# A change to a kernel

A Trainium2 kernel in raw Bass. Each change is traced through the code before it is run; then its result is given, and at the end why.

## The inputs

From the reference program:

~~~python
D_MODEL = 1024
BATCH = 1
SEQ = 256
DEPTH = 2
HEAD_DIM = 64
MOBA_HEADS = D_MODEL // (2 * HEAD_DIM)
MOBA_BLOCK = 256
MOBA_TOPK = 3
NSA_HEADS = D_MODEL // (2 * HEAD_DIM)
NSA_KV_GROUPS = 2
NSA_HEADS_PER_GROUP = NSA_HEADS // NSA_KV_GROUPS
NSA_CMP_BLOCK = 32
NSA_CMP_STRIDE = 16
NSA_CMP_HIDDEN = 256
NSA_SLC_BLOCK = 64
NSA_TOPN = 16
NSA_WINDOW = 512
NSA_FORCE_SCORE = 1e6
FOX_HEADS = D_MODEL // HEAD_DIM
D_FF = 4 * D_MODEL
REL_BUCKETS = 32
REL_MAX_DISTANCE = 1024
QUERY_BLOCK = 128
SEQ_ALIGN = MOBA_BLOCK
RMS_EPS = 1e-5
NEG_INF = -1e30
MOBA_W = MOBA_HEADS * HEAD_DIM
NSA_W = NSA_HEADS * HEAD_DIM
NSA_KV_W = NSA_KV_GROUPS * HEAD_DIM
EVEN_SPLITS = (MOBA_W, MOBA_W, MOBA_W, NSA_W) + (NSA_KV_W,) * 6 + (3 * NSA_HEADS,)
EVEN_IN = sum(EVEN_SPLITS)
FOX_W = FOX_HEADS * HEAD_DIM
ODD_SPLITS = (FOX_W, FOX_W, FOX_W, FOX_HEADS)
ODD_IN = sum(ODD_SPLITS)
N_BIAS_HEADS = MOBA_HEADS + NSA_HEADS
DEPTH_2 = 1
D_MIX = D_MODEL
D_POOL = D_MIX // 2
Q_BLOCK = 128
def setup_inputs(seed=0):
    out = dict(first_inputs(seed))
    for name, value in second_inputs(seed + 1).items():
        if name != "x":
            out[name + "_2"] = value
    return out
def setup_inputs(seed=0):
    import zlib
    import numpy as np
    out = dict(_drawn_inputs(seed))
    spreads = {}
    factors = {'mix_norm': 5.207,
     'cmp_pos_k': 8.0,
     'final_norm': 2.842,
     'b_ada_2': 2.908,
     'g_ffn1_2': 7.293,
     'g_mix_2': 4.866,
     'pool_scale_2': 6.509,
     'g_ffn2_2': 7.564}
    for name, (base, spread) in spreads.items():
        noise = np.random.default_rng([zlib.crc32(name.encode()), seed]).standard_normal(out[name].shape)
        drawn = base * np.exp(spread * noise) if base else spread * noise
        out[name] = jnp.asarray(drawn.astype(out[name].dtype))
    for name, factor in factors.items():
        out[name] = (out[name] * factor).astype(out[name].dtype)
    return out
~~~

## The kernel

This version passes the check below. Parts that the changes do not touch are left out, as marked.

~~~python
# ... lines 1 to 4 stand in the diff
F32 = mybir.dt.float32
F32R = mybir.dt.float32r
ALU = mybir.AluOpType
ACT = mybir.ActivationFunctionType
AX_X = mybir.AxisListType.X
P = 128
T = 256
TT = T // P
D = 1024
KT = D // P
HD = 64
HEADS = 8
# ... lines 17 to 20 left out
N_CMP = 15
V1W = 792
BIG = 1e30
SW = 384
REL = 2 * P + T - 1
# ... lines 26 to 35 left out
ADA_PIECE = 512
ADA_W = 9 * D
COLS = {}
N_COLS = 0
for _name, _n in [("cmp_w2", 256), ("mix0", 8), ("mlp0", 8), ("mix1", 8), ("mlp1", 8), ("gf1", 8), ("gmix", 8), ("gf2", 8),
                  ("pool_scale", 4), ("pos", 32), ("c", 8), ("row_ok", 2),
                  ("w_pool", 512), ("w_forget", 128), ("ident", 128)]:
    COLS[_name] = N_COLS
    N_COLS += _n
PAIR = 3 * HD
NSA_V = 4 * PAIR
# ... lines 47 to 53 stand in the diff
        base = [-(-nc.sbuf_base // 64) * 64]
        def place(name, shape, dt=F32, at=None):
            size = -(-int(np.prod(shape[1:])) * 4 // 64) * 64
            if at is None:
                at = base[0]
                base[0] += size
            t = nc.alloc_sbuf_tensor_at(name, list(shape), dt, offset=at)
            return t
        def sem(name):
            return ctx.enter_context(nc.semaphore(name))
        raw = place("raw", [P, RING, UNIT])
# ... lines 65 to 87 left out
        acc_ada = place("acc_ada", [P, ADA_W])
# ... lines 89 to 92 left out
        fmask = place("fmask", [P, T])
        par_at = base[0]
        par = place("par", [P, N_COLS])
        cmp_bias = place("cmp_bias", [P, 16, 16], at=fmask_at)
        kc = place("kc", [P, 2, 2, 16], F32R)
        vcmp = place("vcmp", [16, 2, HD], at=V_at + 4 * VW["even"] * 4)
# ... lines 99 to 104 left out
        inv_gates = place("inv_gates", [P, TT, 24])
        gates_e = place("gates_e", [P, TT, 24], at=probT_lo_at + 512)
        stat = place("stat", [P, 16, 2])
        modc = place("modc", [P, 9 * KT])
        gainc = place("gainc", [P, 3 * KT])
        silu_c = place("silu_c", [P, KT])
        wf_hi = place("wf_hi", [P, KT, 16], F32R, at=probT_lo_at)
        wf_lo = place("wf_lo", [P, KT, 16], F32R, at=probT_lo_at + KT * 16 * 4)
        fz = place("fz", [16, 4, T], at=tok_at)
        cum = place("cum", [16, T], at=tok_at + 4 * T * 4)
        cum_r = place("cum_r", [112, T], F32R, at=par_at + COLS["cmp_w2"] * 4)
        pick_r = place("pick_r", [112, 2, 16], F32R, at=gates_at)
# ... lines 117 to 128 stand in the diff
        prob = work[:, 2 * SW:6 * SW].rearrange("p (b c) -> p b c", b=4)
        hid_act = work[:, 0:1536].rearrange("p (b c) -> p b c", b=3)
        hid_f = work[:, 1536:2048]
        shifted = work[:, 0:1024].rearrange("p (b c) -> p b c", b=2)
        pair = work[:, 0:1024].rearrange("p (v g t) -> p v g t", v=2, g=2)
        blk = work[:, 1024:1984].rearrange("p (v j n) -> p v j n", v=2, j=16)
        hid30 = place("hid30", [30, 2, 256], at=qkv_at + (8 + 6) * 2 * T * 4)
        pcT = [place(f"pcT{c}", [16, 2, T], at=at_) for c, at_ in enumerate((
            qkv_at + (8 + 6) * 2 * T * 4, qkv_at + (8 + 7) * 2 * T * 4, qkv_at + (16 * 2 + 6) * T * 4,
            V_at + 4 * VW["even"] * 4 + 2 * HD * 4))]
        assert 4 * VW["even"] + 2 * HD + 2 * T <= 3 * TT * D
        pc = cmp_bias
        def pc_(name, n, k=0):
            return par[:, COLS[name] + k:COLS[name] + k + n]
        ident = pc_("ident", P)
        cw2 = pc_("cmp_w2", 256).rearrange("p (v t d) -> p v t d", v=2, t=2)
# ... lines 145 to 155 stand in the diff
        probsT_hi = sem("probsT_hi")
        raw_landed = [sem(f"raw_landed{i}") for i in range(RING)]
        hi_ready = sem("hi_ready")
        lo_ready = sem("lo_ready")
        unit_used = sem("unit_used")
        feat_taken = sem("feat_taken")
        values_taken = sem("values_taken")
        hid_ready = sem("hid_ready")
        h_ready = sem("h_ready")
        sumsq = sem("sumsq")
        mean_ready = sem("mean_ready")
        root_ready = sem("root_ready")
        sums_done = sem("sums_done")
        rows_scaled = sem("rows_scaled")
        bank_turned = sem("bank_turned")
        act_high = sem("act_high")
        act_split = sem("act_split")
        dve_step = sem("dve_step")
        act_step = sem("act_step")
        pool_step = sem("pool_step")
        rel_rows = sem("rel_rows")
# ... lines 177 to 184 stand in the diff
        hidc_ready = sem("hidc_ready")
        ckv_done = sem("ckv_done")
        ckv_taken = sem("ckv_taken")
        cscores = sem("cscores")
        cshifted = sem("cshifted")
        cprobs = sem("cprobs")
        cscaled = sem("cscaled")
        cprobsT = sem("cprobsT")
        cprobsT_sb = sem("cprobsT_sb")
        gates_exp = sem("gates_exp")
        scores_done = sem("scores_done")
# ... lines 196 to 212 left out
        mod_done = sem("mod_done")
        mod_taken = sem("mod_taken")
        gate_done = sem("gate_done")
        gate_taken = sem("gate_taken")
        gain_ready = sem("gain_ready")
        dil_landed = sem("dil_landed")
        row_landed = sem("row_landed")
        pooled_done = sem("pooled_done")
        pooled_taken = sem("pooled_taken")
        out_ready = sem("out_ready")
        out_stored = sem("out_stored")
# ... lines 224 to 229 stand in the diff
            at = (part * TT + t) * VW[kind] + c0
            return bass.AP(V_all, at, [list(V_all[:, 0:1].ap[0])] + [list(c) for c in counts])
        def value_moves(kind):
            moves = []
            for t in range(TT):
                if kind != "dil":
                    moves.append((t, 2 * t, 512, 0, [[PAIR, 4], [2 * HD, 2], [1, HD]], "p (a b c) -> p a b c", dict(b=2, c=HD)))
                if kind == "even":
                    moves.append((t, 2 * t + 1, 256, NSA_V + HD, [[2 * HD, 4], [1, HD]], "p (a c) -> p a c", dict(c=HD)))
                else:
                    moves.append((t, 2 * t + 1, 512, 0 if kind == "dil" else 4 * PAIR, [[PAIR, 4], [2 * HD, 2], [1, HD]],
# ... lines 241 to 256 stand in the diff
        SCALE_LAG, TURN_LAG, ROUND_LAG, PV_LAG = 1, 3, 4, 5
        TURN = {n: 4 * i for i, n in enumerate(
            ["mix0", "even_out", "mlp0", "mix1", "fox_out", "mlp1", "gf1", "gmix", "dil_out", "gf2"])}
        BANK = {"mix0": 0, "mlp0": 4, "mix1": 8, "mlp1": 12, "gf1": 16, "gmix": 20, "pooled": 24, "gf2": 26}
        NORM = {n: 2 * i for i, n in enumerate(
            ["mix0", "mlp0", "mix1", "mlp1", "final", "gf1", "gmix", "gf2", "last"])}
        EPS = {n: (1e-5 if n in ("mix0", "mlp0", "mix1", "mlp1", "final") else 1e-6) for n in NORM}
        SUMS = {n: 3 * i for i, n in enumerate(["out_even", "mlp0", "out_fox", "mlp1", "glu0", "out_dil", "glu1"])}
        feat_before = {}
        n = 0
        for name, k in (("qk_moba", 4), ("q_nsa", 4), ("mlp0", FF1), ("qk_fox", 8), ("mlp1", FF1),
# ... lines 268 to 272 left out
        V_PHASE = {"even": "v_even", "fox": "v_fox", "dil": "uv_dil"}
        V_BEFORE = {"even": 0, "fox": 4, "dil": 8}
# ... lines 275 to 277 left out
        def _(sp):
            for t in range(TT):
                sp.dma_start(h[:, t, :], x[t * P:(t + 1) * P, :]).then_inc(x_landed[t], 16)
            sp.dma_start(par[:, :], cols[:, :]).then_inc(par_landed, 16)
            for u in range(RING):
                sp.dma_start(raw[:, u, :], stream[u]).then_inc(raw_landed[u], 16)
            with sp.Fori(1, N_UNITS // RING) as i:
                for s in range(RING):
                    sp.wait_ge(lo_ready, i * RING + (s - RING + 1))
                    sp.dma_start(raw[:, s, :], stream[i * RING + s]).then_inc(raw_landed[s], 16)
            for u in range(N_UNITS - N_UNITS % RING, N_UNITS):
                sp.wait_ge(lo_ready, u - RING + 1)
                sp.dma_start(raw[:, u % RING, :], stream[u]).then_inc(raw_landed[u % RING], 16)
            for t in range(TT):
                sp.wait_ge(out_ready, t + 1)
                sp.dma_start(out[t * P:(t + 1) * P, :], tok[:, t, :]).then_inc(out_stored, 16)
            sp.wait_ge(out_stored, 16 * TT)
        @block.gpsimd
        def _(pool):
            pool.memset(ones[:, :], 1.0).then_inc(pool_step, 1)
            pool.wait_ge(pool_step, 1)
# ... lines 299 to 308 stand in the diff
            n_ada = ADA_W // ADA_PIECE * KT
            for nb in range(ADA_W // ADA_PIECE):
                c0 = ADA_W - ADA_PIECE * (nb + 1)
                if c0 == 4 * D - ADA_PIECE:
                    pool.wait_ge(logits_ready, EVEN[1])
                    pool.memset(acc_ada[:, 0:4 * D], 0.0).then_inc(pool_step, 1)
                    pool.wait_ge(pool_step, 4)
                    pool.dma_start(acc_ada[0:1, 0:4 * D], b_ada[:, 0:4 * D]).then_inc(bada_landed, 16)
                    pool.wait_ge(bada_landed, 32)
                for k in range(KT):
                    v = KT * nb + k
# ... lines 320 to 324 left out
                    acc = acc_ada[:, c0:c0 + ADA_PIECE]
                    pool.tensor_tensor(acc, acc, part, ALU.add).then_inc(ada_step, 1)
                    pool.wait_ge(ada_step, 2 * v + 2)
                    if v + 2 < n_ada:
                        pool.dma_start(ada_raw[:, s, :], ada[v + 2]).then_inc(ada_landed[s], 16)
        @block.scalar
        def _(act):
            steps = [0]
            def chain(ins):
                steps[0] += 1
                ins.then_inc(act_step, 1)
                act.wait_ge(act_step, steps[0])
# ... lines 337 to 363 left out
            def turn(name, gain, shift=None):
                n, m = BANK[name], TURN[name]
                for c in range(4):
# ... lines 367 to 369 left out
                    for k in range(2):
                        kt = 2 * c + k
                        src = ps[4 + c][:, k * T:(k + 1) * T]
                        if shift is None:
                            ins = nc.scalar.activation(a_hi[:, kt, :], src, ACT.Identity,
                                                       scale=gain[:, kt:kt + 1])
                        else:
                            ins = nc.scalar.activation(shifted[:, c % 2, k * T:(k + 1) * T], src, ACT.Identity,
                                                       bias=shift[:, kt:kt + 1], scale=gain[:, kt:kt + 1])
                    ins.then_inc(act_high, 1)
            def outputs(n_heads, pooled=False):
                act.wait_ge(pv_done, n_heads)
                for c in range(4):
                    src = pooled_y[:, c, :] if pooled and c < 2 else ps[c][:, :]
                    nc.scalar.activation(a_hi[:, 2 * c:2 * c + 2, :], src, ACT.Copy).then_inc(act_high, 1)
            def stack(j, tile, scale, keys):
                for b in range(2):
                    src = ps[4 + j % 4][64 * b:64 * b + 64, :].rearrange("p (a b) -> p a b", a=2)
                    two = k_two if keys else q_two
                    for half in ((b, 1 - b) if keys else (b,)):
                        ins = nc.scalar.activation(two[64 * half:64 * half + 64, tile:tile + 2, b, :], src, ACT.Copy, scale=scale)
# ... lines 391 to 399 left out
            def values(kind):
                last = FIRST[V_PHASE[kind]] + 4
                advance(last + 2)
                for t, bank, w, c0, counts, form, sizes in value_moves(kind):
                    act.wait_ge(unit_used, last)
                    nc.scalar.activation(v_cols(kind, 0, t, c0, counts), ps[bank][:, 0:w].rearrange(form, **sizes),
                                         ACT.Copy).then_inc(val_hi, 1)
            def take_gate(j, banks):
                v = 3 * j + ADA_GATE
                for n in range(2):
                    act.wait_ge(gate_done, 2 * j + n + 1)
                    nc.scalar.activation(acc_ada[:, v * D + 512 * n:v * D + 512 * n + 512], ps[banks[n]][:, :],
                                         ACT.Copy, scale=(1.0 if j == 1 else 0.5)).then_inc(gate_taken, 1)
            def soft(first, last, between=None):
                for i in range(first, last + ROUND_LAG):
# ... lines 415 to 420 left out
                    if i < last:
# ... lines 422 to 425 left out
                        for t, lo, hi in ((1, 0, 256), (0, 256, 384)):
                            kk = k + 8 * t
                            ins = nc.scalar.activation(prob[:, i % 4, lo:hi], logit[:, i % 2, lo:hi], ACT.Exp, scale=-1.0,
                                                       bias=low[:, kk:kk + 1], accum_out=den[:, kk:kk + 1])
# ... lines 430 to 447 left out
            def glu(name):
# ... lines 449 to 467 left out
                        if i is None:
                            advance(a + k + 1)
                        else:
                            round_in_loop(i, 6, a + k)
                n_loop = (FF2 - 1) // 2 - (1 if last else 0)
                with act.Fori(0, n_loop) as i:
                    block_(i, 0)
                    block_(i, 1)
                sent[0] = u0 + 2 + 6 * n_loop + 2
                if last:
                    block_(None, 2 * n_loop)
# ... lines 479 to 501 stand in the diff
                act.wait_ge(unit_used, u0 + j + 1)
                stack(j, 4 + 2 * (j % 2), -0.125 if j < 2 else 1.0, j == 2)
            advance(u0 + 3 + RING)
            act.wait_ge(unit_used, u0 + 4)
            for v in range(2):
                for g in range(2):
                    src = ps[7][64 * g:64 * g + 64, v * T:(v + 1) * T]
                    nc.scalar.activation(pair[0:64, v, g, :], src, ACT.Copy)
                    ins = nc.scalar.activation(pair[64:128, v, g, 0:T - 1], src[:, 1:T], ACT.Copy)
            ins.then_inc(feat_taken, 1)
# ... lines 512 to 539 left out
            act.dma_start(fmask[:, :], fox_mask).then_inc(mask_landed, 16)
# ... lines 541 to 548 left out
            def forget():
                act.wait_ge(fz_taken, 1)
                chain(nc.scalar.activation(fz[:, 2, :], fz[:, 1, :], ACT.Exp))
                nc.scalar.activation(fz[:, 3, :], fz[:, 2, :], ACT.Ln, bias=1.0).then_inc(fz_exp, 1)
# ... lines 553 to 567 left out
            act.dma_start(dil_b, dil_bias).then_inc(dil_landed, 16)
            act.dma_start(poolm, pool_mat).then_inc(dil_landed, 16)
# ... lines 570 to 580 left out
            values("dil")
# ... lines 582 to 604 left out
        def _(dve):
            steps = [0]
            def chain(ins):
                steps[0] += 1
                ins.then_inc(dve_step, 1)
                dve.wait_ge(dve_step, steps[0])
# ... lines 611 to 619 left out
            def norm(name, sums=None, gate=None, gain=None, dst=None, done=None):
# ... lines 621 to 647 left out
                def scale(t):
# ... lines 649 to 653 left out
                    else:
                        nc.vector.scalar_tensor_tensor(out=dst[:, t, :], in0=h[:, t, :], scalar=y, in1=gain,
# ... lines 656 to 666 left out
            def turn(name, gain=None):
                n = TURN[name]
                for c in range(4):
                    dve.wait_ge(act_high, n + c + 1)
                    if gain is None:
                        src, tiles = shifted[:, c % 2, :].rearrange("p (a b) -> p a b", a=2), slice(2 * c, 2 * c + 2)
                        chain(nc.vector.tensor_copy(a_hi[:, tiles, :], src))
                        ins = nc.vector.tensor_tensor(a_lo[:, tiles, :], src, a_hi[:, tiles, :].bitcast(F32), ALU.subtract)
# ... lines 675 to 680 left out
            def outputs(name, pooled=False):
                n = TURN[name]
                for c in range(4):
                    dve.wait_ge(act_high, n + c + 1)
                    src = pooled_y[:, c, :] if pooled and c < 2 else ps[c][:, :]
                    nc.vector.tensor_tensor(a_lo[:, 2 * c:2 * c + 2, :], src.rearrange("p (a b) -> p a b", a=2),
                                            a_hi[:, 2 * c:2 * c + 2, :].bitcast(F32), ALU.subtract).then_inc(act_split, 1)
            def stack(j, tile, scale, keys):
                for b in range(2):
                    rows_ = slice(64 * b, 64 * b + 64)
                    src = ps[4 + j % 4][rows_, :].rearrange("p (a b) -> p a b", a=2)
                    hi = (k_two if keys else q_two)[rows_, tile:tile + 2, b, :]
                    dst = k_lo[rows_, tile:tile + 2, :] if keys else q_two[64 * (1 - b):64 * (1 - b) + 64, tile:tile + 2, b, :]
                    ins = nc.vector.scalar_tensor_tensor(out=dst, in0=src, scalar=scale, in1=hi.bitcast(F32),
# ... lines 695 to 705 left out
            def values(kind):
# ... lines 707 to 709 left out
                for part in range(2):
                    for t in range(TT):
                        nc.vector.memset(v_cols(kind, part, t, HD, [[PAIR, 8 if kind == "fox" else 4], [1, HD]]).bitcast(F32), 0.0)
                        if kind == "even":
                            nc.vector.memset(v_cols(kind, part, t, NSA_V, [[2 * HD, 5], [1, HD]]).bitcast(F32), 0.0)
                for k, (t, bank, w, c0, counts, form, sizes) in enumerate(value_moves(kind)):
                    dve.wait_ge(val_hi, V_BEFORE[kind] + k + 1)
                    nc.vector.tensor_tensor(v_cols(kind, 1, t, c0, counts), ps[bank][:, 0:w].rearrange(form, **sizes),
                                            v_cols(kind, 0, t, c0, counts).bitcast(F32), ALU.subtract).then_inc(values_taken, 1)
            def heads_(first, last, between=None):
                for i in range(first, last + ROUND_LAG):
                    if i < last:
                        k, bias = heads[i][0], heads[i][5]
                        dve.wait_ge(scores_done, i + 1)
                        if i >= 2:
                            dve.wait_ge(probs_ready, i - 1)
# ... lines 726 to 732 stand in the diff
                    if first <= j < last:
                        k, gate = heads[j][0], heads[j][6]
                        w, d = wgt[:, k:k + 9:8], den[:, k:k + 9:8]
                        dve.wait_ge(probs_ready, j + 1)
                        if gate is None:
                            nc.vector.reciprocal(w, d).then_inc(weight_ready, 1)
                        else:
                            chain(nc.vector.tensor_tensor(w, gate, d, ALU.mult))
                            nc.vector.reciprocal(w, w).then_inc(weight_ready, 1)
                    m = i - ROUND_LAG
                    if m >= first:
# ... lines 744 to 746 left out
                    if first <= j < last:
                        dve.wait_ge(weight_ready, j + 1)
                        for t, lo, hi in ((1, 0, 256), (0, 256, 384)):
                            kk = heads[j][0] + 8 * t
                            p_ = prob[:, j % 4, lo:hi]
# ... lines 752 to 762 left out
            def mlp(name):
# ... lines 764 to 766 left out
                def hidden(slot, f, x):
# ... lines 768 to 770 left out
                    src = hid_act[:, slot, :]
                    nc.vector.tensor_tensor(hid_f, src, src, ALU.mult).then_inc(hid_ready, 1)
# ... lines 773 to 810 left out
                        take_rest(i * 6 + (a + 3), (a + 3) % RING)
                        take_rest(i * 6 + (a + 4), (a + 4) % RING)
                n_loop = (FF2 - 1) // 2 - (1 if last else 0)
                with dve.Fori(0, n_loop) as i:
                    block_(i, 0)
                    block_(i, 1)
                sent[0] = u0 + 2 + 6 * n_loop + 2
                if last:
                    block_(None, 2 * n_loop)
                    block_(None, 2 * n_loop + 1)
            nc.vector.memset(kc[:, :, :, 15:16].bitcast(F32), 0.0)
# ... lines 822 to 832 stand in the diff
                advance(FIRST["q_nsa"] + j + RING)
                dve.wait_ge(feat_hi, f_hi["q_nsa"] + j + 1)
# ... lines 835 to 840 stand in the diff
                    src = bass.AP(work, v * 512 + g * T, [list(pair[:, v, g, :].ap[0]), [2, 16], [16, 15]])
                    dst = blk[:, v, :, 15 * g:15 * g + 15]
                    chain(nc.vector.tensor_tensor(dst, src, pos.unsqueeze(2).to_broadcast([P, 16, 15]), ALU.add))
                chain(nc.vector.tensor_copy(blk_hi[:, v], blk[:, v]))
                nc.vector.tensor_tensor(blk_lo[:, v], blk[:, v], blk_hi[:, v].bitcast(F32), ALU.subtract).then_inc(blocks_ready, 1)
            values("even")
            dve.wait_ge(gates_exp, 1)
            nc.vector.tensor_scalar(inv_gates[:, :, :], gates_e[:, :, :], 1.0, None, ALU.add).then_inc(dve_step, 1)
            steps[0] += 1
            advance(FIRST["cmp"] + 4 + 2)
            def compressed(i):
# ... lines 852 to 855 left out
                if i == 1:
# ... lines 857 to 861 left out
                    nc.vector.tensor_tensor(pc[:, :, 0:15], pc[:, :, 0:15], low[:, 0:16].unsqueeze(2).to_broadcast([P, 16, 15]),
                                            ALU.subtract).then_inc(cshifted, 1)
                if i == 3:
                    dve.wait_ge(cprobs, 1)
                    chain(nc.vector.tensor_reduce(den[:, 0:16], pc[:, :, 0:15], AX_X, ALU.add))
                    w0 = wgt[:, 0:16].rearrange("p (t h) -> p t h", t=2)
                    d0 = den[:, 0:16].rearrange("p (t h) -> p t h", t=2)
                    chain(nc.vector.tensor_tensor(w0, inv_gates[:, :, :].rearrange("p t (h b) -> p t h b", b=3)[:, :, :, 0], d0, ALU.mult))
                    chain(nc.vector.reciprocal(w0, w0))
                    for t in range(TT):
                        nc.vector.tensor_scalar(w0[:, t, :], w0[:, t, :], pc_("row_ok", 1, t), None, ALU.mult).then_inc(dve_step, 1)
                    steps[0] += 2
# ... lines 874 to 880 stand in the diff
            norm("mlp0", sums="out_even")
            turn("mlp0", gain=pc_("mlp0", KT))
            mlp("mlp0")
            norm("mix1", sums="mlp0")
            turn("mix1", gain=pc_("mix1", KT))
            nc.vector.tensor_copy(wf_hi[:, :, :], wf).then_inc(wf_ready, 1)
            dve.wait_ge(wf_ready, 1)
# ... lines 888 to 893 stand in the diff
            def forget_sums():
                dve.wait_ge(fz_exp, 1)
                chain(nc.vector.tensor_scalar(fz[:, 0, :], fz[:, 0, :], 0.0, None, ALU.min))
                chain(nc.vector.tensor_tensor(fz[:, 0, :], fz[:, 0, :], fz[:, 3, :], ALU.subtract))
                chain(nc.vector.memset(fz[:, 1, :], 1.0))
                chain(nc.vector.tensor_tensor_scan(cum[:, :], fz[:, 1, :], fz[:, 0, :], 0.0, ALU.mult, ALU.add))
                chain(nc.vector.memset(cum_r[:, :].bitcast(F32), 0.0))
                chain(nc.vector.memset(pick_r[:, :, :].bitcast(F32), 0.0))
                for r in (0, 64):
                    chain(nc.vector.tensor_copy(cum_r[r:r + 16, :], cum[:, :]))
                    nc.vector.tensor_tensor(cum_r[r + 32:r + 48, :], cum[:, :], cum_r[0:16, :].bitcast(F32), ALU.subtract).then_inc(cum_ready, 1)
# ... lines 905 to 918 left out
            norm("final", sums="mlp1", gain=row[:, :], dst=h, done=(h_ready, 2))
# ... lines 920 to 925 left out
            norm("gmix", sums="glu0", gate=acc_ada[:, 2 * D:3 * D])
            turn("gmix")
            features("qk_dil", 2)
            values("dil")
# ... lines 930 to 934 left out
            norm("gf2", sums="out_dil", gate=acc_ada[:, 5 * D:6 * D])
# ... lines 936 to 938 left out
            norm("last", sums="glu1", gate=acc_ada[:, 8 * D:9 * D], gain=row[:, :], dst=tok, done=(out_ready, 1))
        @block.tensor
        def _(pe):
            def three(dst, l_hi, l_lo, r_hi, r_lo, start, stop):
                nc.tensor.matmul(dst, l_hi, r_lo, start=start, stop=False)
                nc.tensor.matmul(dst, l_lo, r_hi, start=False, stop=False)
                return nc.tensor.matmul(dst, l_hi, r_hi, start=False, stop=stop)
# ... lines 946 to 998 left out
            def modulation(j):
                for k in range(3 * j * KT, (3 * j + 2) * KT):
                    ins = nc.tensor.matmul(ps[MOD_BANK[j]][:, k:k + 1], acc_ada[:, k * P:(k + 1) * P], ones[:, 0:1], start=True, stop=True)
                ins.then_inc(mod_done, 1)
            def gate_rows(j, banks):
                v = 3 * j + ADA_GATE
                for n in range(2):
                    nc.tensor.matmul(ps[banks[n]][:, :], ones[:, :], acc_ada[:, v * D + 512 * n:v * D + 512 * n + 512],
# ... lines 1007 to 1013 left out
            def attend(first, last, values, kind, between=None):
                fox = kind == "fox"
                for i in range(first, last + PV_LAG):
                    if i < last:
                        _, qt_, kt_, b = heads[i][:4]
                        if kind != "dil" and first + 1 <= i < first + TURN_LAG:
# ... lines 1020 to 1024 left out
                        for t, lo, w in ((1, 0, 256), (0, 256, 128)):
                            qs = slice(t * P, (t + 1) * P)
                            nc.tensor.matmul(bank[:, lo:lo + w], q_two[:, qt_, b, qs], k_two[:, kt_, b, 0:w], start=True, stop=False)
                            ins = nc.tensor.matmul(bank[:, lo:lo + w], q_two[half, qt_, b, qs], k_lo[half, kt_, 0:w],
                                                   start=False, stop=not fox)
                            if fox:
                                hf = i - first
                                rows_ = slice(64 * b, 64 * b + 48)
                                pick, minus = pick_r[rows_, 0, hf:hf + 1], pick_r[rows_, 1, hf:hf + 1]
                                nc.tensor.matmul(bank[:, lo:lo + w], pick.to_broadcast([48, P]), cum_r[rows_, 0:w],
                                                 start=False, stop=False)
                                ins = nc.tensor.matmul(bank[:, lo:lo + w], cum_r[rows_, qs],
                                                       minus.to_broadcast([48, w]), start=False, stop=True)
# ... lines 1038 to 1041 left out
                    if first <= j < last:
# ... lines 1043 to 1045 left out
                        for c, src in enumerate((256, 0, 128)):
                            ins = nc.tensor.transpose(ps[4 + j % 2][:, c * P:(c + 1) * P], prob[:, j % 4, src:src + P], ident)
                        ins.then_inc(probsT_done, 1)
                    j = i - PV_LAG
                    if j >= first:
# ... lines 1051 to 1054 left out
                        c0 = feat % 2 * T
                        bank = ps[feat // 2]
                        if first == EVEN[0] and j >= HEADS and (j - HEADS) % 4 == 0:
                            if j == HEADS:
                                pe.wait_ge(cprobsT_sb, 4)
                            for half in range(2):
                                hh = 2 * (feat - 4) + half
                                nc.tensor.matmul(bank[64 * half:64 * half + 64, c0:c0 + T], vcmp[0:15, hh // 4, :], pcT[hh // 2][0:15, hh % 2, :],
                                                 start=True, stop=False)
                        pe.wait_ge(probsT_ready, j + 1)
                        three(bank[:, c0:c0 + T], standing(kind, 0, 0, v0), standing(kind, 1, 0, v0), probT_hi[:, j % 2, 0:T],
                              probT_lo[:, j % 2, 0:T], opens, False)
                        ins = three(bank[:, c0 + P:c0 + T], standing(kind, 0, 1, v0), standing(kind, 1, 1, v0),
                                    probT_hi[:, j % 2, T:SW], probT_lo[:, j % 2, T:SW], False, closes)
                        ins.then_inc(pv_done, 1)
            TURNED = ["mix0", "mlp0", "mix1", "mlp1", "gf1", "gmix", "gf2"]
# ... lines 1071 to 1086 stand in the diff
                v, half = j // 2, j % 2
                u = u0 + j
                pe.wait_ge(lo_ready, u + 1)
                pe.wait_ge(blocks_ready, v + 1)
                pe.wait_ge(feat_taken, 8)
                wh = w_hi[:, u % RING, :].rearrange("p (k c) -> p k c", k=8)
                wl = w_lo[:, u % RING, :].rearrange("p (k c) -> p k c", k=8)
                for k in range(8):
                    ins = three(ps[4 + v][0:30, 0:256], blk_hi[:, v, 8 * half + k, :], blk_lo[:, v, 8 * half + k, :],
                                wh[:, k, :], wl[:, k, :], half == 0 and k == 0, half == 1 and k == 7)
                ins.then_inc(unit_used, 1)
# ... lines 1098 to 1104 left out
            def compressed(i):
# ... lines 1106 to 1116 left out
                if i == 1:
                    pe.wait_ge(ckv_taken, 3)
                    for t in range(TT):
                        for hh in range(HEADS):
                            k, g = 8 * t + hh, hh // 4
                            q_ = q_two[:, 4 + hh % 4, g, t * P:(t + 1) * P]
# ... lines 1123 to 1125 left out
                if 6 <= i < 10:
# ... lines 1127 to 1130 left out
                    for k in range(4):
                        hh, t = 2 * c + k // 2, k % 2
                        ins = nc.tensor.transpose(ps[2 + c % 2][0:15, k * P:(k + 1) * P], pc[:, 8 * t + hh, 0:15], ident)
# ... lines 1134 to 1235 left out
            attend(*DIL, values=10, kind="dil", between=pool_and_modulation)
# ... lines 1237 to 1239 left out
def rel_buckets(d):
    n = np.maximum(d, 0)
    nf = np.maximum(n, 1).astype(np.float32)
    large = 16 + (np.log(nf / np.float32(16)) / np.float32(np.log(64.0)) * np.float32(16)).astype(np.int32)
    return np.where(n < 16, n, np.minimum(large, 31))
def shape_constants():
    f = np.float32
    def pick(d):
        m = np.zeros((33, d.size), f)
        b = rel_buckets(d)
        m[b, np.arange(d.size)] = -1.0
# ... lines 1251 to 1259 stand in the diff
    ok = (dist >= 0) & (count > 0)
    logs = np.log(np.where(ok, count, 1.0))
    dil = np.stack([np.where(ok, dist * 2.0 ** -(hh + 1) - logs, BIG) for hh in range(HEADS)], axis=1).astype(f)
    tt = np.arange(T)
    pool = np.zeros((P, 4, TT, T), f)
    for g, w in enumerate((2, 4, 8, 16)):
        m = ((tt[:, None] <= tt[None, :]) & (tt[:, None] > tt[None, :] - w)) / np.minimum(tt[None, :] + 1, w)
# ... lines 1267 to 1273 stand in the diff
        return w.reshape(KT, P, n, T).transpose(2, 1, 0, 3).reshape(n, P, UNIT)
    def rows(w):
        n, width = w.shape[0] // T, w.shape[1]
        u = w.reshape(n, 2, P, width).transpose(0, 2, 1, 3).reshape(n, P, 2 * width)
        if 2 * width < UNIT:
            u = np.concatenate([u, np.zeros((n, P, UNIT - 2 * width), u.dtype)], axis=2)
        return u
    def mlp(w1, w2):
        first, second = feats(w1), rows(w2)
        order = [first[0:1]]
        for j in range(FF1 - 1):
# ... lines 1285 to 1293 left out
    nq = w[:, 1536:2048].reshape(D, 2, 4, HD).transpose(0, 2, 1, 3).reshape(D, 512)
    c = {n: w[:, 2048 + 128 * i:2176 + 128 * i] for i, n in enumerate(("kc", "vc", "ks", "vs", "kw", "vw"))}
    parts = [feats(w[:, 0:1024])]
    parts += [feats(np.concatenate([nq, c["ks"], c["kw"], c["kc"], c["vc"]], axis=1))]
    parts += [rows(np.concatenate([w[:, 1024:1536], c["vs"], c["vw"], w[:, 2816:2840]], axis=1))]
    parts += [feats(a[n][0].reshape(2, 1024, 256).transpose(1, 0, 2).reshape(1024, 512)) for n in ("cmp_k_w1", "cmp_v_w1")]
    parts += [rows(a["even_w_out"][0])]
    parts += mlp(a["mlp_w1"][0], a["mlp_w2"][0])
    wo = a["odd_w_in"][0]
    parts += [feats(wo[:, 0:2048]), rows(wo[:, 2048:3072]), rows(a["odd_w_out"][0])]
    parts += mlp(a["mlp_w1"][1], a["mlp_w2"][1])
    parts += glu(a["w1_gate_2"][0], a["w1_up_2"][0], a["w1_down_2"][0])
    w2 = a["w_in_2"][0]
    parts += [feats(w2[:, 512:1536]), rows(np.concatenate([w2[:, 0:512], w2[:, 1536:2048]], axis=1)), rows(a["w_out_2"][0])]
    parts += glu(a["w2_gate_2"][0], a["w2_up_2"][0], a["w2_down_2"][0])
    stream = np.concatenate(parts, axis=0)
    assert stream.shape == (N_UNITS, P, UNIT)
    n = ADA_W // ADA_PIECE
# ... lines 1312 to 1318 stand in the diff
        col(a["g_ffn1_2"][0]), col(a["g_mix_2"][0]), col(a["g_ffn2_2"][0]), col(a["pool_scale_2"][0]),
        col(a["cmp_pos_k"][0].reshape(-1)), col(a["cmp_pos_v"][0].reshape(-1)), col(a["c_2"][0]), row_ok,
        a["w_pool_2"][0].transpose(1, 0, 2).reshape(P, 512),
        wo[:, 3072:3088].reshape(KT, P, 16).transpose(1, 0, 2).reshape(P, 128), np.eye(P, dtype=np.float32)], axis=1)
# ... lines 1323 to 1329 stand in the diff
def kernel(**inputs):
    import concourse.bacc as bacc
    from concourse.bass_utils import run_bass_kernel_spmd
    arrays = {k: np.ascontiguousarray(v) for k, v in lay_out({k: np.asarray(v) for k, v in inputs.items()}).items()}
    nc = bacc.Bacc("TRN2", target_bir_lowering=False, num_devices=1)
    args = {k: nc.dram_tensor("in_" + k, v.shape, mybir.dt.from_np(v.dtype), kind="ExternalInput").ap() for k, v in arrays.items()}
    out = nc.dram_tensor("out", (T, D), F32, kind="ExternalOutput").ap()
    build(nc, out=out, **args)
    r = run_bass_kernel_spmd(nc, [{"in_" + k: v for k, v in arrays.items()}], core_ids=[0])
    return r.results[0]["out"].reshape(1, T, D)
~~~

## The check

Each version is built for the chip and then run in the instruction-level simulator with its race detector on. The run must end, and the outputs must be finite and agree with the reference within bounds. A version can fail by a data race, a semaphore race, a deadlock, NaN or inf, wrong values, a read of memory that it has not written, or a refusal by the build. The simulator fills memory that was never written with NaN and refuses most reads of bytes that still belong to an earlier tile. The race detector takes semaphore waits and drains, with what follows from them, as order. Queue order serves between TensorE's matmuls and transposes, except in the row-tile case below; on another engine it does not order a compute instruction's write after an earlier compute instruction's read, whatever the distance. It also counts as data races, when nothing orders them, two engines on one PSUM bank and 32-partition quadrant, reads included; two matmuls from different row tiles of one tiling mode into one bank and quadrant; and two Pool instructions in which different Q7 cores both read or both write the same 16 partitions, the cores being counted from each operand's start partition. A wait on an engine's compute instruction covers its earlier compute instructions. Most reads of SBUF or PSUM bytes last written under another tensor's name are refused, padding included.

## Change 1, to the kernel above

~~~diff
--- before.py
+++ after.py
@@ -1,4 +1,5 @@
 from contextlib import ExitStack
+from functools import partial
 import numpy as np
 import concourse.bass as bass
 from concourse import mybir
@@ -47,7 +48,7 @@
 VW = {"even": NSA_V + HD + 4 * 2 * HD, "fox": 8 * PAIR, "dil": 4 * PAIR}
 ADA_SHIFT, ADA_SCALE, ADA_GATE = 0, 1, 2
 SET_CMP, SET_MOBA, SET_SLC, SET_WIN, SET_FOX0, SET_FOX1, SET_DIL = range(7)
-def build(nc, stream, ada, cols, x, rel_table, rel_pick, cmp_pick, fox_mask, dil_bias, pool_mat,
+def build(nc, stream, ada, cols, x, rel_table, rel_pick, fox_mask, dil_bias, pool_mat,
           b_ada, b_forget, final_norm, g_final, out):
     ctx = ExitStack()
     with ctx:
@@ -117,12 +118,15 @@
         bfor = stat[0:16, 8, 0:1]
         relt = place("relt", [33, 16], at=qkv_at + (8 + 7) * 2 * T * 4)
         assert base[0] <= nc.sbuf_usable_end, (base[0], nc.sbuf_usable_end)
-        rel_bias = acc_ada[:, 0:16 * T].rearrange("p (a b) -> p a b", a=16)
+        rel_band = acc_ada[:, 0:16 * T].rearrange("p (a b) -> p a b", a=16)
+        def rel_bias(hh, c0):
+            return bass.AP(acc_ada, hh * T + T - 1 - c0, [list(acc_ada[:, 0:1].ap[0]), [-1, T - c0]])
+        def rel_late(c0, n):
+            return bass.AP(acc_ada, HEADS * T + T - 1 - c0, [list(acc_ada[:, 0:1].ap[0]), [T, HEADS], [-16, n]])
         dil_b = acc_ada[:, 0:2 * D].rearrange("p (a b) -> p a b", a=8)
         poolm = acc_ada[:, 3 * D:5 * D].rearrange("p (g k t) -> p g k t", g=4, k=2)
         rpick = work[0:33, 0:REL]
         rrow = work[0:16, 1024:1024 + REL]
-        cpick = acc_ada[0:33, 16 * T:16 * T + N_CMP * P]
         u_rows = tok[:, 0, :].rearrange("p (t c) -> p t c", t=TT)
         pooledT = tok[:, 1, :].rearrange("p (g t) -> p g t", g=4)
         logit = work[:, 0:2 * SW].rearrange("p (b c) -> p b c", b=2)
@@ -145,11 +149,11 @@
         w_pool = pc_("w_pool", 512).rearrange("p (g d) -> p g d", g=4)
         wf = pc_("w_forget", 128).rearrange("p (k h) -> p k h", k=KT)
         ps = [ctx.enter_context(nc.psum_tensor(f"bank{i}", [P, 512], F32)) for i in range(8)]
-        rel_dram = nc.dram_tensor("rel_scratch", (16, P, REL + 1), F32)
+        rel_dram = nc.dram_tensor("rel_scratch", (16, REL + 1), F32)
         par_landed = sem("par_landed")
         x_landed = [sem("x_landed0"), sem("x_landed1")]
         pick_landed = sem("pick_landed")
-        cpick_landed = sem("cpick_landed")
+        bfor_landed = sem("bfor_landed")
         mask_landed = sem("mask_landed")
         feat_hi = sem("feat_hi")
         val_hi = sem("val_hi")
@@ -177,8 +181,6 @@
         rel_rows_sb = sem("rel_rows_sb")
         rel_stored = sem("rel_stored")
         rel_landed = sem("rel_landed")
-        cbias_done = sem("cbias_done")
-        cbias_taken = sem("cbias_taken")
         blocks_ready = sem("blocks_ready")
         hidden_rows = sem("hidden_rows")
         hidden_turned = sem("hidden_turned")
@@ -224,6 +226,8 @@
         heads = []
         def head(s, hh, qt, kt, b, v0, bias, gate, feat, opens):
             heads.append((16 * s + hh, qt, kt, b, v0, bias, gate, feat, hh % 2, opens))
+        def dil_bias_of(hh, c0):
+            return dil_b[:, hh, c0:T]
         def pair_col(hh):
             return PAIR * (hh // 2) + HD * (hh % 2)
         def v_cols(kind, part, t, c0, counts):
@@ -241,16 +245,16 @@
                                   "p (a b c) -> p a b c", dict(b=2, c=HD)))
             return moves
         for hh in range(HEADS):
-            head(SET_MOBA, hh, hh // 2, hh // 2, hh % 2, pair_col(hh), rel_bias[:, hh, :], None, hh // 2, hh % 2 == 0)
+            head(SET_MOBA, hh, hh // 2, hh // 2, hh % 2, pair_col(hh), partial(rel_bias, hh), None, hh // 2, hh % 2 == 0)
         for hh in range(HEADS):
             g = hh // 4
             for s, kt_, v, br in ((SET_SLC, 4, g, 1), (SET_WIN, 5, 2 + g, 2)):
-                head(s, hh, 4 + hh % 4, kt_, g, NSA_V + HD + 2 * HD * v - HD * (hh % 2), rel_bias[:, 8 + hh, :], inv_gates[:, :, 3 * hh + br],
+                head(s, hh, 4 + hh % 4, kt_, g, NSA_V + HD + 2 * HD * v - HD * (hh % 2), partial(rel_bias, 8 + hh), inv_gates[:, :, 3 * hh + br],
                      4 + hh // 2, False)
         for hh in range(2 * HEADS):
-            head(SET_FOX0 + hh // 8, hh % 8, hh // 2, hh // 2, hh % 2, pair_col(hh), fmask[:, :], None, hh // 2, hh % 2 == 0)
+            head(SET_FOX0 + hh // 8, hh % 8, hh // 2, hh // 2, hh % 2, pair_col(hh), lambda c0: fmask[:, c0:T], None, hh // 2, hh % 2 == 0)
         for hh in range(HEADS):
-            head(SET_DIL, hh, hh // 2, hh // 2, hh % 2, pair_col(hh), dil_b[:, hh, :], None, 4 + hh // 2, hh % 2 == 0)
+            head(SET_DIL, hh, hh // 2, hh // 2, hh % 2, pair_col(hh), partial(dil_bias_of, hh), None, 4 + hh // 2, hh % 2 == 0)
         EVEN = (0, 24)
         FOX = (24, 40)
         DIL = (40, 48)
@@ -299,10 +303,13 @@
             pool.memset(relt[32:33, :], 1.0).then_inc(pool_step, 1)
             for s in range(2):
                 pool.dma_start(ada_raw[:, s, :], ada[s]).then_inc(ada_landed[s], 16)
-            pool.wait_ge(cbias_taken, 1)
+            pool.wait_ge(rel_rows_sb, 1)
+            pool.dma_start(rel_dram[:, 0:REL], rrow).then_inc(rel_stored, 16)
             pool.wait_ge(pool_step, 2)
             pool.memset(acc_ada[:, 4 * D:9 * D], 0.0).then_inc(pool_step, 1)
             pool.wait_ge(pool_step, 3)
+            pool.wait_ge(rel_stored, 16)
+            pool.dma_start(rel_band, bass.AP(rel_dram, 0, [[1, P], [REL + 1, 16], [1, T]])).then_inc(rel_landed, 16)
             pool.dma_start(acc_ada[0:1, 4 * D:9 * D], b_ada[:, 4 * D:9 * D]).then_inc(bada_landed, 16)
             pool.wait_ge(bada_landed, 16)
             pool.wait_ge(silu_ready, 1)
@@ -479,23 +486,16 @@
                     block_(None, 2 * n_loop + 1)
             for dst, src in ((relt[0:32, :], rel_table), (rpick, rel_pick)):
                 act.dma_start(dst, src).then_inc(pick_landed, 16)
-            for dst, src in ((cpick, cmp_pick), (bfor[:, :], b_forget)):
-                act.dma_start(dst, src).then_inc(cpick_landed, 16)
+            act.dma_start(bfor[:, :], b_forget).then_inc(bfor_landed, 16)
             act.wait_ge(dve_step, 1)
             norm("mix0")
             act.wait_ge(rel_rows, 1)
             nc.scalar.activation(rrow, ps[0][0:16, 0:REL], ACT.Copy).then_inc(rel_rows_sb, 1)
-            act.wait_ge(rel_rows_sb, 1)
-            act.dma_start(rel_dram[:, :, 0:REL], rrow.unsqueeze(1).to_broadcast([16, P, REL])).then_inc(rel_stored, 16)
             advance(2)
             act.wait_ge(par_landed, 16)
             turn("mix0", gain=pc_("mix0", KT))
             nc.scalar.activation(silu_c[:, :], pc_("c", KT), ACT.Silu).then_inc(silu_ready, 1)
             features("qk_moba", 2)
-            act.wait_ge(rel_stored, 16)
-            for hh in range(16):
-                band = bass.AP(rel_dram, hh * P * (REL + 1) + P - 1, [[REL, P], [1, T]])
-                act.dma_start(rel_bias[:, hh, :], band).then_inc(rel_landed, 16)
             u0 = FIRST["q_nsa"]
             for j in range(3):
                 advance(u0 + j + RING)
@@ -726,7 +726,7 @@
                         for t, lo, hi in ((1, 0, 256), (0, 256, 384)):
                             kk = k + 8 * t
                             ins = nc.vector.tensor_tensor_reduce(
-                                logit[:, i % 2, lo:hi], ps[6 + i % 2][:, lo:hi], bias[:, 256 - (hi - lo):256],
+                                logit[:, i % 2, lo:hi], ps[6 + i % 2][:, lo:hi], bias(256 - (hi - lo)),
                                 1.0, 4 * BIG, ALU.add, ALU.min, low[:, kk:kk + 1])
                         ins.then_inc(logits_ready, 1)
                     j = i - SCALE_LAG
@@ -822,11 +822,6 @@
             chain(nc.vector.memset(stat[:, 9, :], 1.0))
             norm("mix0")
             advance(2)
-            dve.wait_ge(cbias_done, 1)
-            late = ps[2][:, 0:8 * N_CMP].rearrange("p (n c) -> p c n", n=N_CMP)
-            nc.vector.memset(cmp_bias[:, 0:8, 7:15], BIG)
-            nc.vector.tensor_copy(cmp_bias[:, 0:8, 0:7], late[:, :, 8:15])
-            nc.vector.tensor_copy(cmp_bias[:, 8:16, 0:15], late).then_inc(cbias_taken, 1)
             turn("mix0", gain=pc_("mix0", KT))
             features("qk_moba", 2)
             for j in range(3):
@@ -835,6 +830,7 @@
                 stack(j, 4 + 2 * (j % 2), -0.125 if j < 2 else 1.0, j == 2)
             advance(FIRST["q_nsa"] + 3 + RING)
             dve.wait_ge(feat_taken, feat_before["q_nsa"] + 4)
+            dve.wait_ge(rel_stored, 16)
             for v in range(2):
                 pos = pc_("pos", 16, 16 * v)
                 for g in range(2):
@@ -874,7 +870,12 @@
                     dve.wait_ge(dve_step, steps[0])
                     nc.vector.tensor_tensor(pc[:, :, 0:15], pc[:, :, 0:15], wgt[:, 0:16].unsqueeze(2).to_broadcast([P, 16, 15]),
                                             ALU.mult).then_inc(cscaled, 1)
-            dve.wait_ge(rel_landed, 16 * 16)
+            dve.wait_ge(rel_landed, 16)
+            nc.vector.memset(cmp_bias[:, 0:8, 7:15], BIG)
+            nc.vector.tensor_copy(cmp_bias[:, 0:8, 0:7], rel_late(159, 7))
+            nc.vector.tensor_copy(cmp_bias[:, 8:16, 0:15], rel_late(31, 15)).then_inc(dve_step, 1)
+            steps[0] += 1
+            dve.wait_ge(dve_step, steps[0])
             heads_(*EVEN, between=compressed)
             outputs("even_out")
             advance(FIRST["out_even"] + 4 + 1)
@@ -888,6 +889,7 @@
             nc.vector.tensor_tensor(wf_lo[:, :, :], wf, wf_hi[:, :, :].bitcast(F32), ALU.subtract).then_inc(wf_ready, 1)
             def forget_logits():
                 dve.wait_ge(fz_done, 1)
+                dve.wait_ge(bfor_landed, 16)
                 chain(nc.vector.tensor_scalar(fz[:, 0, :], ps[0][0:16, 0:T], bfor[:, 0:1], None, ALU.add))
                 chain(nc.vector.tensor_scalar(fz[:, 1, :], fz[:, 0, :], -1.0, None, ALU.mult))
                 nc.vector.tensor_tensor(fz[:, 1, :], fz[:, 1, :], fz[:, 0, :], ALU.min).then_inc(fz_taken, 1)
@@ -1071,16 +1073,11 @@
             pe.wait_ge(pick_landed, 32)
             pe.wait_ge(pool_step, 2)
             nc.tensor.matmul(ps[0][0:16, 0:REL], relt[:, :], rpick, start=True, stop=True).then_inc(rel_rows, 1)
-            pe.wait_ge(cpick_landed, 32)
-            for n in range(N_CMP):
-                ins = nc.tensor.matmul(ps[2][:, 8 * n:8 * n + 8], cpick[:, n * P:(n + 1) * P], relt[:, 8:16], start=True, stop=True)
-            ins.then_inc(cbias_done, 1)
             pe.wait_ge(par_landed, 16)
             norm_turn("mix0")
             features_phase("qk_moba", 4, TURN["mix0"])
             features_phase("q_nsa", 4)
             pe.wait_ge(rel_rows_sb, 1)
-            pe.wait_ge(cbias_taken, 1)
             rows_phase("v_even", V1W)
             u0 = FIRST["cmp"]
             for j in range(4):
@@ -1251,9 +1248,8 @@
         m[0:32, d < 0] = 0.0
         m[32, d < 0] = BIG
         return m
-    rel_pick = pick(255 - np.arange(REL))
+    rel_pick = pick(np.arange(REL) - P + 1)
     q = np.arange(P)
-    cmp_pick = np.concatenate([pick(P + q - (16 * n + 31)) for n in range(N_CMP)], axis=1)
     dist = P + q[:, None] - np.arange(T)[None, :]
     fox_mask = np.where(dist < 0, BIG, 0.0).astype(f)
     count = (dist <= 128).astype(f) + (dist % 4 == 0) + (dist % 16 == 0)
@@ -1267,7 +1263,7 @@
         m = (m - np.eye(T)).astype(f)
         pool[:, g] = m.reshape(TT, P, T).transpose(1, 0, 2)
     row_ok = (np.arange(T) >= 31).astype(f).reshape(TT, P).T
-    return rel_pick, cmp_pick, fox_mask, dil, pool, row_ok
+    return rel_pick, fox_mask, dil, pool, row_ok
 def lay_out(a):
     def feats(w):
         n = w.shape[1] // T
@@ -1312,7 +1308,7 @@
     ada = a["w_ada_2"][0].reshape(KT, P, n, ADA_PIECE).transpose(2, 0, 1, 3)[::-1].reshape(n * KT, P, ADA_PIECE)
     def col(v):
         return v.reshape(-1, P).T
-    rel_pick, cmp_pick, fox_mask, dil, pool, row_ok = shape_constants()
+    rel_pick, fox_mask, dil, pool, row_ok = shape_constants()
     w2s = np.stack([a[n][0].reshape(2, P, HD) for n in ("cmp_k_w2", "cmp_v_w2")]).transpose(2, 0, 1, 3).reshape(P, 256)
     cols = np.concatenate([
         w2s, col(a["mix_norm"][0]), col(a["mlp_norm"][0]), col(a["mix_norm"][1]), col(a["mlp_norm"][1]),
@@ -1323,7 +1319,7 @@
     assert cols.shape == (P, N_COLS)
     return {
         "stream": stream, "ada": ada, "cols": cols, "x": a["x"][0], "rel_table": a["rel_bias"],
-        "rel_pick": rel_pick, "cmp_pick": cmp_pick, "fox_mask": fox_mask, "dil_bias": dil, "pool_mat": pool,
+        "rel_pick": rel_pick, "fox_mask": fox_mask, "dil_bias": dil, "pool_mat": pool,
         "b_ada": a["b_ada_2"], "b_forget": a["odd_b_forget"][0].reshape(16, 1),
         "final_norm": a["final_norm"], "g_final": a["g_final_2"],
     }
~~~

### Trace

1. The hunks, in order.
 - Import of `partial`; `cmp_pick` leaves the signature.
 - `rel_band` views acc_ada[:, 0:4096]; `rel_bias` and `rel_late` become functions returning reversed access patterns; `cpick` goes.
 - `rel_dram` shrinks to (16, 512); `cpick_landed` becomes `bfor_landed`; `cbias_done` and `cbias_taken` go.
 - `heads[i][5]` becomes a function of c0.
 - The store to `rel_dram` and the band load move to the Pool queue.
 - ACT loses the store, its waits and the 16 band loads.
 - `heads_` calls `bias(256 - (hi - lo))`.
 - DVE builds cmp_bias from the band just before the heads, waits on `rel_stored` before blk and on `bfor_landed` before bfor.
 - PE loses the 15 cpick matmuls into bank 2 and two waits.
 - On the host, `rel_pick` is reversed and `cmp_pick` is gone.

2. Does the reversed band give the same bias? REL = 2*128 + 256 - 1 = 511. The new row holds column m for distance m - 127. The load pattern `[[1, P], [REL + 1, 16], [1, T]]` puts row element p + t at acc_ada[p, hh*256 + t], so its distance is p + t - 127. `rel_bias(hh, 0)` starts at 255 and steps -1: column j has distance p + 128 - j, right for query tile 1. With c0 = 128 it starts at 127 over 128 columns: distance p - j, right for tile 0. The last index is 0 in both cases, so no neighbouring head is touched. The old form read row element 127 - p + t with distance 255 minus that, which is also 128 + p - t. The values agree.

3. Does `rel_late` match the removed matmuls? `rel_late(31, 15)` starts at 8*256 + 224 and steps -16: block n has distance p + 128 - 31 - 16n, the old `P + q - (16 * n + 31)`; n = 14 reaches index 0. `rel_late(159, 7)` starts at 96: distance p - 31 - 16n, the old blocks 8 to 14; n = 6 reaches index 0. Blocks 7 to 14 of tile 0 have distance at most 127 - 143 < 0, so BIG is right. Shapes are [P, 8, 7] and [P, 8, 15] on both sides, with heads 8 to 15 selected by `HEADS * T`. Column 15 is unwritten, but the printed uses of pc take 0:15.

4. Bounds and written bytes in DRAM. The store writes columns 0 to 510 of each 512-wide row. The load reads at most 127 + 255 = 382. Nothing unwritten is read, and both accesses go through `rel_dram`. The load follows `pool.wait_ge(rel_stored, 16)`, the full increment of the single store. The Trainium skill's DMA page says that the full completion count, not a shared queue, shows data landed; that wait supplies it.

5. Is rrow stable while Pool stores it? ACT writes work[0:16, 1024:1535] and increments `rel_rows_sb`; Pool waits for 1 before issuing the DMA. Later writers of those bytes: blk at work[:, 1024:1984] on DVE, now behind `dve.wait_ge(rel_stored, 16)`. ACT's pair uses only columns 0 to 1023. ACT's prob starts at column 768, but its exponentials use logits that DVE makes after that wait. The removed ACT wait on `rel_stored` therefore leaves no printed writer uncovered.

6. Does the band land in free memory? acc_ada[:, 0:4096] is exactly 0:4D, and Pool's first memset of acc_ada covers 4D:9D, so the two are disjoint. The old cpick lay at 4096 to 6015, the reason for the wait on `cbias_taken`; its reader is gone. The later writer is `pool.memset(acc_ada[:, 0:4 * D], 0.0)` after `logits_ready` reaches 24. Each head's second reduce carries that increment, so 24 covers all 24 heads and the cmp_bias copies issued before them on DVE. There is no write after an unfinished read.

7. The cmp_bias block on DVE. `dve.wait_ge(rel_landed, 16)` meets the one load's 16, where 256 was expected of 16 loads before. The memset and two copies write disjoint columns or query tiles; the last increments dve_step, `steps[0]` goes up by one, and DVE waits for it before `compressed`. A wait on an engine's compute instruction covers its earlier compute instructions, so all three are visible. cmp_bias shares bytes with fmask, whose ACT load stands later; the lines that order it are left out, but the end of pc's use has not moved.

8. Are the negative steps legal? The operands are fp32 in SBUF, dim 0 is acc_ada's own partition step, and later dims stay inside a row: the partition rule on the Trainium skill's SBUF page holds. The VectorE page names step ±1 for a perf mode, so descending patterns exist there; -16 is an ordinary element step. Input and output do not overlap, so the split-port order is harmless.

9. PSUM. DVE's read of bank 2 and PE's matmuls there are both gone, so dropping `cbias_taken` before `rows_phase` frees nothing still in use. Bank 0, read by ACT for rrow, keeps `pe.wait_ge(rel_rows_sb, 1)`. The printed turn and feature reads take banks 4 to 7.

10. Does relt lose cover? relt is read only by the `rel_rows` matmul now. ACT waits `rel_rows`, and the features that reuse qkv bytes come after further PE work in queue order. rpick lies under shifted and pair, which ACT writes after that wait.

11. bfor. Its old cover was PE's `cpick_landed` of 32, reaching DVE through PE. Now `dve.wait_ge(bfor_landed, 16)` stands directly before the read, and one DMA supplies 16.

12. Can the queues lock? Pool needs `rel_rows_sb`, which needs ACT past norm("mix0") and PE's first matmul, which needs `pick_landed` 32 and pool_step 2. Both Pool memsets and the ada loads precede the new wait, so nothing is circular. DVE's waits on `rel_stored` and `rel_landed` need Pool's store and band load, which stand behind that wait. Each new count has one producer and one threshold, so no increment can stand in for another.

13. The bias functions. c0 is 0 for hi - lo = 256 and 128 for 128. fmask and dil_b return `c0:T`, the old slice. `partial` binds hh per head, so no late-binding loop variable appears; the fox lambda uses no hh.

14. Weighing: no fault follows from the printed lines. The riskiest access is Pool's read of rrow under the later blk write, closed by `dve.wait_ge(rel_stored, 16)`; next is the reversed read of the band, closed by `rel_landed` and the index arithmetic. The forecast is a pass, with residual doubt over omitted lines and the builder's treatment of negative steps.

Verdict before the run: it passes the check (chance of passing: 87 in 100).

### Result

The version passed the check. It also gave the right result on a Trainium2 chip.

## Why change 1 passed

A near version failed with a data race:

~~~text
RaceCondition: Single-core race (core 0)
WRITE(work_57) without proper synchronization with prior op READ(work_57) that updates rel_stored to 16, but this WRITE only waited on rel_stored >= 0. The prior op is SDMA packets on SWDGE queue 0 (qPoolDynamic) engines 0,1,2,3,4,5,6,7,8,9,10,11,12,13,14,15 (#2 on engine 0).
Prior Instruction I-158 :  PL DMACopy wait:S[rel_rows_sb]>=1 out=[dt.float32@rel_scratch_set:[[512, 16], [1, 511]]] in=[dt.float32@work_57_set+1024:[[3072, 16], [1, 511]]] queue=qPoolDynamic mode=Copy oob_is_err=True cce_op=AluOpType.bypass single_packet=False ant_dge_precooked=False  update:S[rel_stored]+=16
[cut]
~~~

From that version to this one:

~~~diff
--- before.py
+++ after.py
@@ -831,4 +831,5 @@
             advance(FIRST["q_nsa"] + 3 + RING)
             dve.wait_ge(feat_taken, feat_before["q_nsa"] + 4)
+            dve.wait_ge(rel_stored, 16)
             for v in range(2):
                 pos = pc_("pos", 16, 16 * v)
~~~

The easiest place to break was the life of `rrow`, work columns 1024 to 1534 on partitions 0 to 15. The store to `rel_dram` now leaves from Pool after `pool.wait_ge(rel_rows_sb, 1)`, while DVE writes `blk`, columns 1024 to 1983 of the same tensor. What keeps it right is `dve.wait_ge(rel_stored, 16)` before the `blk` loop.

The near version lacks only that line. Its message gives the read as Pool's `DMACopy` I-158 from `work_57`, which raises `rel_stored` to 16, and says the racing write to `work_57` waited only on `rel_stored >= 0`. The writer is not named; it is likely the first `tensor_tensor` into `blk`.

Before the change, ACT issued the store and ran `act.wait_ge(rel_stored, 16)` before filling `pair` and raising `feat_taken`. DVE's `feat_taken` wait then covered the store too. Moving the store to Pool and dropping ACT's wait on `rel_stored` removed that cover; here DVE's own wait restores it.

The rule, that a compute instruction's write over bytes a DMA still reads needs the DMA's completion, is shown by the message; the Trainium skill's DMA page adds that only the full 16 means everything has landed. The band indices also hold: `rel_bias` and `rel_late` both end at element 0 of their head and give the old distances.

The trace in hindsight. The forecast was right. Step 5 decided it: it found `blk` over `rrow` and closed it with `dve.wait_ge(rel_stored, 16)`, the line whose absence makes the near version race. The index sums recount: 127 + 255 = 382 below 511, 224 - 16*14 = 0 and 96 - 16*6 = 0. Step 7's remark on the later fmask load rested on left-out lines. The pass settles the doubt about negative steps: the build took the -1 and -16 patterns, and the simulator and the chip both gave right values.

To carry over. When a DMA that reads a scratch buffer moves to another queue and the old queue's completion wait goes with it, list the later writers of those bytes and check that each still waits, directly or through another engine, on the full completion count.
